# A change to a kernel

A Trainium2 kernel in Tile for eight cores. Each change is traced through the code before it is run; then its result is given, and at the end why.

## The inputs

From the reference program:

~~~python
D_MODEL = 1024
BATCH = 1
SEQ = 512
DEPTH = 1
CHUNK = 64
PLE_DIM = 256
HEAD_DIM = 64
SWA_HEADS = 8
SWA_KV_HEADS = 2
SWA_GROUP = SWA_HEADS // SWA_KV_HEADS
WINDOW = 128
SWA_BLOCK = WINDOW
FOX_HEADS = 8
FOX_BLOCK = 128
D_FF = 4 * D_MODEL
N_BRANCH = 2
RMS_EPS = 1e-6
SWA_Q = SWA_HEADS * HEAD_DIM
SWA_KV = SWA_KV_HEADS * HEAD_DIM
FOX_W = FOX_HEADS * HEAD_DIM
GATE_W = N_BRANCH * D_MODEL
SPLIT_POINTS = tuple(np.cumsum([SWA_Q, SWA_KV, SWA_KV, FOX_W, FOX_W, FOX_W, FOX_HEADS]).tolist())
D_IN = SPLIT_POINTS[-1] + GATE_W
kernel_name = "hybrid_swa_sink_fox_gated_block"
_drawn_inputs = setup_float32
def setup_float32(seed: int = 0) -> dict:
    key = jax.random.key(0)
    ks = jax.random.split(key, 18)
    def dense(k, fan_in, fan_out):
        return jax.random.normal(k, (DEPTH, fan_in, fan_out), jnp.float32) * fan_in ** -0.5
    def gain(k, shape):
        return 1.0 + 0.02 * jax.random.normal(k, shape, jnp.float32)
    return {
        "x": jax.random.normal(ks[0], (BATCH, SEQ, D_MODEL), jnp.float32),
        "p": jax.random.normal(ks[1], (DEPTH, BATCH, SEQ, PLE_DIM), jnp.float32),
        "g_mix": gain(ks[2], (DEPTH, D_MODEL)),
        "w_in": dense(ks[3], D_MODEL, D_IN),
        "b_forget": 3.0 + 0.5 * jax.random.normal(ks[4], (DEPTH, FOX_HEADS), jnp.float32),
        "swa_sinks": 0.5 * jax.random.normal(ks[5], (DEPTH, SWA_HEADS), jnp.float32),
        "w_br_swa": dense(ks[6], SWA_Q, D_MODEL),
        "w_br_fox": dense(ks[7], FOX_W, D_MODEL),
        "w_mix_out": dense(ks[8], D_MODEL, D_MODEL),
        "g_mlp": gain(ks[9], (DEPTH, D_MODEL)),
        "w_ff1": dense(ks[10], D_MODEL, D_FF),
        "w_ff2": dense(ks[11], D_FF, D_MODEL),
        "g_ple": gain(ks[12], (DEPTH, D_MODEL)),
        "w_ple_gate": dense(ks[13], D_MODEL, D_MODEL),
        "w_ple_proj": dense(ks[14], PLE_DIM, D_MODEL),
        "g_final": gain(ks[15], (D_MODEL,)),
    }
def setup_float32(seed=0):
    import zlib
    import numpy as np
    out = dict(_drawn_inputs(seed))
    spreads = {}
    factors = {'g_mix': 7.913,
     'swa_sinks': 8.0,
     'g_mlp': 9.432,
     'g_ple': 200.0,
     'g_final': 23.847,
     'p': 8.0,
     'w_ple_gate': 8.0,
     'w_ple_proj': 8.0}
    for name, (base, spread) in spreads.items():
        noise = np.random.default_rng([zlib.crc32(name.encode()), seed]).standard_normal(out[name].shape)
        drawn = base * np.exp(spread * noise) if base else spread * noise
        out[name] = __import__('jax').numpy.asarray(drawn.astype(out[name].dtype))
    for name, factor in factors.items():
        out[name] = (out[name] * factor).astype(out[name].dtype)
    return out
def setup_inputs():
    return {k: jnp.asarray(v).astype(jnp.bfloat16) for k, v in setup_float32(0).items()}
~~~

## The kernel

This version passes the check below.

~~~python
import concourse.bass as bass
from concourse import mybir
from concourse.libnrt import PhysicalAddress, get_dma_mask_from_physical, logical_to_physical_core_id
from concourse.masks import make_identity
BF = mybir.dt.bfloat16
F16 = mybir.dt.float16
F32 = mybir.dt.float32
AF = mybir.ActivationFunctionType
ALU = mybir.AluOpType
AX = mybir.AxisListType
ET = mybir.EngineType
ALL8 = ("core_a", "core_b", "hbm")
GROUPS = [list(range(8))]
EPS = 1e-6
NEG = -1e30
LNEXP = "natural_log_exp_and_others"
SIGM = "sigmoid_and_others"
def input_shard_spec():
    return {
        "p": (None, None, ALL8, None),
        "x": (None, ALL8, None),
        "b_forget": (None, ALL8),
        "swa_sinks": (None, ALL8),
        "w_ff1": (None, None, ALL8),
        "w_ff2": (None, ALL8, None),
    }
def kernel(tc, ins, outs):
    nc = tc.nc
    with (
        tc.sbuf_pool(name="sb", bufs=1) as sb,
        tc.sbuf_pool(name="wk", bufs=3) as wk,
        tc.psum_pool(name="ps", bufs=1) as pp,
        tc.manual_schedule(engines={ET.PE, ET.Activation, ET.DVE, ET.SP}),
    ):
        body(tc, nc, ins, outs[0], sb, wk, pp)
def body(tc, nc, ins, out, sb, wk, pp):
    V, S, G, T, D = nc.vector, nc.scalar, nc.gpsimd, nc.tensor, nc.sync
    def psA(name, dt=F32, shape=(128, 512)):
        return pp.tile(list(shape), dt, name=name, tag="A", bufs=4)
    def psB(name, dt=F32, shape=(128, 512)):
        return pp.tile(list(shape), dt, name=name, tag="B", bufs=2)
    def psC(name, dt=F32, shape=(128, 512)):
        return pp.tile(list(shape), dt, name=name, tag="C", bufs=2)
    def after(later, earlier):
        tc.add_manual_dep(later.ins, earlier.ins.name,
                          mybir.DependencyInfo(mybir.DependencyClass.Sync, mybir.DependencyReason.DATA),
                          reason="order of loads")
        return later
    S.preload_act_table_set(LNEXP)
    xo = sb.tile([64, 1024], BF, name="xo")
    S.dma_start(out=xo[:], in_=ins["x"][0])
    w_in = ins["w_in"][0].rearrange("(k p) n -> p k n", p=128)
    wf8 = sb.tile([128, 8, 8], BF, name="wf8")
    S.dma_start(out=wf8[:], in_=w_in[:, :, 2304:2312])
    graw = sb.tile([8, 4, 128], BF, name="graw")
    gnames = ("g_mix", "g_mlp", "g_ple", "g_final")
    def load_g(i):
        src = ins[gnames[i]][:] if i == 3 else ins[gnames[i]][0]
        return (S if i == 0 else D).dma_start(out=graw[:, i, :], in_=src.rearrange("(k p) -> k p", p=128))
    load_g(0)
    bfo = sb.tile([128, 1], BF, name="bfo")
    S.dma_start(out=bfo[:], in_=ins["b_forget"][:, :].to_broadcast([128, 1]))
    wbr = sb.tile([128, 8, 1024], BF, name="wbr", tag="big16")
    def load_br(h):
        D.dma_start(out=wbr[0:64, h:h + 2, :], in_=ins["w_br_swa"][0, h * 64:(h + 2) * 64].rearrange("(h d) n -> d h n", d=64))
        D.dma_start(out=wbr[64:128, h:h + 2, :], in_=ins["w_br_fox"][0, h * 64:(h + 2) * 64].rearrange("(h d) n -> d h n", d=64))
    pid = D.partition_id()
    QA, QB, KA, KB = (sb.tile([128, 512], F16, name=nm) for nm in ("QA", "QB", "KA", "KB"))
    sph = sb.tile([128, 4, 128], F16, name="sph")
    vz = sb.tile([128, 4, 3, 64], F16, name="vz")
    sinkc = sb.tile([128, 1], BF, name="sinkc")
    wq = sb.tile([128, 8, 128], BF, name="wq")
    wkk = sb.tile([128, 8, 128], BF, name="wkk")
    wv = sb.tile([128, 8, 128], BF, name="wv")
    wf = sb.tile([128, 8, 1], BF, name="wf")
    wg = sb.tile([128, 8, 256], BF, name="wg")
    kv = (pid // 4) * 64
    D.dma_start(out=wq[:, :, 0:64], in_=w_in[:, :, bass.ds(pid * 64, 64)])
    D.dma_start(out=wq[:, :, 64:128], in_=w_in[:, :, bass.ds(pid * 64 + 768, 64)])
    D.dma_start(out=wkk[:, :, 0:64], in_=w_in[:, :, bass.ds(kv + 512, 64)])
    D.dma_start(out=wkk[:, :, 64:128], in_=w_in[:, :, bass.ds(pid * 64 + 1280, 64)])
    zero = sb.tile([128, 512], BF, name="zero")
    V.memset(zero[:], 0.0)
    slopes = sb.tile([128, 8], F32, name="slopes")
    for h in range(8):
        V.memset(slopes[:, h:h + 1], 2.0 ** (-(h + 1)))
    islopes = sb.tile([128, 8], F32, name="islopes")
    for h in range(8):
        V.memset(islopes[:, h:h + 1], 2.0 ** (h + 1))
    pid_s = S.partition_id()
    myslope = sb.tile([128, 1], F32, name="myslope")
    S.copy(myslope[:], slopes[:, bass.ds(pid_s, 1)])
    myislope = sb.tile([128, 1], F32, name="myislope")
    S.copy(myislope[:], islopes[:, bass.ds(pid_s, 1)])
    onesb = sb.tile([128, 128], BF, name="onesb")
    V.memset(onesb[:], 1.0)
    eps = sb.tile([128, 1], F32, name="eps")
    V.memset(eps[:], EPS)
    ramp = sb.tile([128, 32], BF, name="ramp")
    V.tensor_tensor_scan(ramp[:], onesb[:, 0:32], zero[:, 0:32], 0.0, op0=ALU.add, op1=ALU.add)
    rampT = sb.tile([128, 32], BF, name="rampT")
    V.transpose(rampT[:], ramp[:])
    idb = sb.tile([128, 128], BF, name="idb")
    V.memset(idb[:], 0.0)
    for i in range(4):
        r = slice(32 * i, 32 * i + 32)
        V.tensor_tensor(idb[r, r], ramp[r, :], rampT[r, :], op=ALU.is_equal)
    def warm(n, w=512, ps=None):
        t = (ps or psB)("warm")
        for _ in range(n):
            T.matmul(t[:, 0:w], zero[:, 0:128], zero[:, 0:w], start=True, stop=True)
    warm(40, 64)
    xops = [psA("xops", BF, (128, 4, 64)) for _ in range(2)]
    for k in range(8):
        T.transpose(xops[k // 4][:, k % 4, :], xo[:, k * 128:(k + 1) * 128], idb[0:64, 0:64])
    gps = psC("gps", BF, (128, 4, 8))
    gT = sb.tile([128, 32], F32, name="gT")
    T.transpose(gps[:, 0, :], graw[:, 0, :], idb[0:8, 0:8])
    V.tensor_copy(gT[:, 0:8], gps[:, 0, :])
    def gB(i, k0, k1, w=64):
        return gT[:, 8 * i + k0:8 * i + k1].unsqueeze(2).to_broadcast([128, k1 - k0, w])
    def rstd_tail(sp, nm):
        ln = sb.tile([128, 64], F32, name="ln" + nm)
        S.activation(ln[:], sp[:], AF.Ln, bias=eps[:], scale=1.0 / 1024)
        r = sb.tile([128, 64], F32, name="r" + nm)
        S.activation(r[:], ln[:], AF.Exp, scale=-0.5)
        return r
    def stat_mm(sp, sq, k0, k1):
        for k in range(k0, k1):
            T.matmul(sp[:], onesb[:], sq[:, k, :], start=k == 0, stop=k == 7)
    H = ((0, 4), (4, 8))
    UA = ((0, 1), (1, 2), (2, 4), (4, 6), (6, 8))
    PIECES = ((0, 1), (1, 3), (3, 8))
    def norm_mul(nm, hg, r, pieces):
        u = []
        for i, (a, b) in enumerate(pieces):
            t = sb.tile([128, b - a, 64], F16, name=f"{nm}{i}")
            last = V.tensor_tensor(t[:], hg[:, a:b, :], r[:].unsqueeze(1).to_broadcast([128, b - a, 64]), op=ALU.mult)
            u.append(t)
        return u, last
    def gather_u(u, nm, tag, pieces):
        res = []
        for i, (a, b) in enumerate(pieces):
            t = sb.tile([128, b - a, 8, 64], F16, name=f"{nm}{i}", tag=f"{tag}{i}")
            with tc.collective(replica_groups=GROUPS, shared_outs=[t[:]], sems=1, stream=f"{nm}{i}") as cc:
                (recv,) = cc.sems
                inc = cc.remote_dma_broadcast_einops(t[:], u[i][:], remote_sem=recv, repeat="R p k f -> S p k R f")
                cc.wait_inc(recv, inc, acquire=[t[:]])
            res += [t[:, k] for k in range(b - a)]
        return res
    sq1 = sb.tile([128, 8, 64], BF, name="sq1")
    xg = sb.tile([128, 8, 64], F32, name="xg")
    ssp1 = psC("ssp1", F32, (128, 64))
    for i, (a, b) in enumerate(H):
        S.activation(sq1[:, a:b], xops[i][:], AF.Square)
        V.tensor_tensor(xg[:, a:b], xops[i][:], gB(0, a, b), op=ALU.mult)
        warm(1 if i else 3, 128)
        stat_mm(ssp1, sq1, a, b)
    r1 = rstd_tail(ssp1, "1")
    S.copy(wf[:], wf8[:, :, bass.ds(pid_s, 1)])
    xT = sb.tile([128, 8, 64], BF, name="xT")
    for i, (a, b) in enumerate(H):
        S.copy(xT[:, a:b], xops[i][:])
    u1, last_u1 = norm_mul("u1", xg, r1, UA)
    warm(20, 128)
    ua = gather_u(u1, "ua", "ua", UA)
    def load_w(t, ap, k0, k1, dep=None):
        r = ap.rearrange("(k p) n -> p k n", p=128)
        i = D.dma_start(out=t[:, k0:k1, :], in_=r[:, k0:k1, :])
        if dep is not None:
            after(i, dep)
    after(D.dma_start(out=wv[:, :, 0:64], in_=w_in[:, :, bass.ds(kv + 640, 64)]), last_u1)
    D.dma_start(out=wv[:, :, 64:128], in_=w_in[:, :, bass.ds(pid * 64 + 1792, 64)])
    D.dma_start(out=sinkc[:], in_=ins["swa_sinks"][:, :].to_broadcast([128, 1]))
    for i in range(2):
        D.dma_start(out=wg[:, i * 4:i * 4 + 4, :], in_=w_in[:, i * 4:i * 4 + 4, bass.ds(pid * 256 + 2312, 256)])
    for i in range(1, 4):
        load_g(i)
    po = sb.tile([64, 256], BF, name="po")
    D.dma_start(out=po[:], in_=ins["p"][0, 0])
    for h in range(0, 8, 2):
        load_br(h)
    wmix = sb.tile([128, 8, 1024], BF, name="wmix")
    for k in range(0, 5):
        load_w(wmix, ins["w_mix_out"][0], k, k + 1)
    tri = sb.tile([128, 512], F16, name="tri")
    G.memset(tri[:], 1.0)
    G.affine_select(out=tri[:], in_=tri[:], compare_op=ALU.is_ge, fill=0.0, base=0,
                    pattern=[[1, 512]], channel_multiplier=-1)
    cmask = sb.tile([128, 128], BF, name="cmask")
    G.memset(cmask[:], 0.0)
    G.affine_select(out=cmask[:], in_=cmask[:], compare_op=ALU.is_ge, fill=NEG, base=0,
                    pattern=[[-1, 128]], channel_multiplier=1)
    dist = sb.tile([128, 256], F32, name="dist")
    G.iota(dist[:], [[-1, 256]], base=128, channel_multiplier=1, allow_small_or_imprecise_dtypes=True)
    idh = sb.tile([128, 128], F16, name="idh")
    V.tensor_copy(idh[:], idb[:])
    idq = sb.tile([128, 128], F16, name="idq")
    V.tensor_scalar(idq[:], idb[:], 1.0 / 256, None, op0=ALU.mult)
    dmask = sb.tile([128, 257], BF, name="dmask")
    V.scalar_tensor_tensor(dmask[:, 0:256], dist[:], -1.0, dist[:], op0=ALU.mult, op1=ALU.min)
    V.memset(dmask[0:64, 192:256], NEG)
    V.memset(dmask[64:128, 0:64], NEG)
    dslope = sb.tile([128, 128], BF, name="dslope")
    V.tensor_scalar(dslope[:], idb[:], myslope[:], None, op0=ALU.mult)
    losel = sb.tile([64, 1], F32, name="losel")
    V.memset(losel[:], 0.0)
    V.memset(losel[0:2, :], -1.0)
    V.memset(losel[0:1, :], 0.0)
    V.memset(sph[:], 0.0)
    G.memset(QB[0:64, :], 0.0)
    G.memset(QB[0:3, :], 1.0)
    G.memset(QA[64:128, :], 0.0)
    G.memset(KA[64:128, :], 0.0)
    G.memset(vz[:, :, 1, :], 0.0)
    LAND = ((1, 2), (2, 3), (3, 5), (5, 7), (7, 8))
    land = [sb.tile([64, b - a, 1024], BF, name=f"land{a}") for a, b in LAND]
    for t in land:
        G.memset(t[:], 0.0)
    qp = psA("qp")
    kp = psA("kp")
    def qk_mm(w, p, k0, k1):
        for k in range(k0, k1):
            T.matmul(p[:], w[:, k, :], ua[k], start=k == 0, stop=k == 7)
    def f_mm():
        for t in range(4):
            for k in range(8):
                T.matmul(fps[:, t:t + 1], ua[k][:, 2 * t:2 * t + 2, :], wf[:, k, :], start=k == 0, stop=k == 7)
    vps = {}
    def v_mm(i):
        p = psB("vps", F32, (128, 2, 128))
        for t in range(2):
            for k in range(8):
                T.matmul(p[:, t, :], ua[k][:, 4 * i + 2 * t:4 * i + 2 * t + 2, :], wv[:, k, :], start=k == 0, stop=k == 7)
        vps[i] = p
    def evac_half(eng, t, p, r, sc=1.0):
        r = slice(64 * r, 64 * r + 64)
        if eng is S:
            S.activation(t[r, :], p[r, :], AF.Copy, scale=sc)
        else:
            V.tensor_scalar(t[r, :], p[r, :], sc, None, op0=ALU.mult)
    fps = psC("fps", F32, (128, 4))
    lf, na, sp = (sb.tile([128, 4], F32, name=nm) for nm in ("lf", "na", "sp"))
    def sp_in():
        V.tensor_scalar(lf[:], fps[:], bfo[:], None, op0=ALU.add)
        V.scalar_tensor_tensor(na[:], lf[:], -1.0, lf[:], op0=ALU.mult, op1=ALU.min)
    def sp_act():
        S.activation(na[:], na[:], AF.Exp)
        S.activation(na[:], na[:], AF.Ln, bias=1.0)
    def sp_hi():
        V.scalar_tensor_tensor(sp[:], lf[:], 0.0, na[:], op0=ALU.min, op1=ALU.subtract)
        V.tensor_scalar(sph[:, :, 0:2], sp[:].unsqueeze(2).to_broadcast([128, 4, 2]), -1.0, None, op0=ALU.mult)
        V.scalar_tensor_tensor(sph[:, :, 2], sp[:], -1.0, sph[:, :, 0], op0=ALU.mult, op1=ALU.subtract)
    def v_out(eng, i):
        (S.copy if eng is S else V.tensor_copy)(vz[:, 2 * i:2 * i + 2, 0:3:2, :],
                                                vps[i][:].rearrange("p t (h d) -> p t h d", h=2))
    cps = psC("cps")
    chi = sb.tile([64, 512], F16, name="chi")
    def dec_mm():
        for t in range(4):
            T.matmul(cps[:, t * 128:512], sph[:, t, :], tri[:, 0:512 - t * 128], start=t == 0, stop=t == 3)
    def c_hi():
        S.copy(chi[:], cps[0:64, :])
    def c_lo():
        V.scalar_tensor_tensor(KB[0:64, :], chi[:], losel[:], cps[0:64, :], op0=ALU.mult, op1=ALU.add)
    oTs = []
    def oT_init(i):
        t = psC("oT")
        T.matmul(t[:, 256 * i:256 * i + 256], zero[:, 0:128], zero[:, 0:256], start=True, stop=False, skip_group_check=True)
        oTs.append(t)
    oS = sb.tile([128, 512], F16, name="oS")
    gsend = sb.tile([128, 2, 512], F16, name="gsend")
    class Unit:
        def __init__(self, half, n):
            self.half, self.n = half, n
            self.kb0 = (n - 1 if n else 0) if half == 0 else 0
            self.nk = n + 1 - self.kb0
            self.w = self.nk * 128
        def scores(self):
            qs = slice(self.n * 128, (self.n + 1) * 128)
            ks = slice(self.kb0 * 128, (self.n + 1) * 128)
            w = self.w
            s = self.s = psA("s")
            if self.half == 0:
                T.matmul(s[:, 0:w + 1], dslope[:], dmask[:, 256 - w:257], start=True, stop=False)
                T.matmul(s[:, 0:w], QA[:, qs], KA[:, ks], start=False, stop=True)
                self.we = w + 1
            else:
                T.matmul(s[:, 0:w], QB[:, qs], KB[:, ks], start=True, stop=False)
                T.matmul(s[:, w - 128:w], idb[:], cmask[:], start=False, stop=True)
                self.we = w
        def rmax(self):
            self.nm = wk.tile([128, 1], F32, name="nm", bufs=6)
            V.tensor_reduce(self.nm[:], self.s[:, 0:self.we], axis=AX.X, op=ALU.max, negate=True)
        def exp(self):
            self.P = wk.tile([128, 513], F16, name="P", bufs=6)
            self.rs = wk.tile([128, 1], F32, name="rs", bufs=6)
            S.activation(self.P[:, 0:self.we], self.s[:, 0:self.we], AF.Exp, bias=self.nm[:], accum_out=self.rs[:])
        def recip(self):
            self.rc = wk.tile([128, 1], F32, name="rc", bufs=8)
            V.reciprocal(self.rc[:], self.rs[:])
        def diag(self, eng):
            self.dr = wk.tile([128, 128], F16, name="dr", bufs=8)
            eng.tensor_scalar(self.dr[:], idh[:], self.rc[:], None, op0=ALU.mult)
        def trans(self):
            self.pt = psB("pt")
            for j in range(self.nk):
                T.matmul(self.pt[:, j * 128:(j + 1) * 128], self.P[:, j * 128:(j + 1) * 128], self.dr[:], start=True, stop=True)
        def evac(self, eng):
            self.PT = wk.tile([128, 512], F16, name="PT", bufs=8)
            (S.copy if eng is S else V.tensor_copy)(self.PT[:, 0:self.w], self.pt[:, 0:self.w])
        def pv(self):
            h, n = self.half, self.n
            for j in range(self.nk):
                T.matmul(oTs[n // 2][:, n * 128:(n + 1) * 128], vz[:, self.kb0 + j, h:h + 2, :],
                         self.PT[:, j * 128:(j + 1) * 128], start=False, stop=False, skip_group_check=True)
    gall = sb.tile([128, 2, 8, 64], F16, name="gall")
    def gate_act(b, gp):
        r = S.activation(gsend[:, b, :], gp[:], AF.Sigmoid)
        dst = gall[:, b]
        with tc.collective(replica_groups=GROUPS, shared_outs=[dst], sems=1, stream=f"g{b}") as cc:
            (recv,) = cc.sems
            inc = cc.remote_dma_broadcast_einops(dst, gsend[:, b, :], remote_sem=recv, rearrange="R p (S f) -> S p R f")
            cc.wait_inc(recv, inc, acquire=[dst])
        return r
    A = [Unit(0, n) for n in range(4)]
    B = [Unit(1, n) for n in range(4)]
    oT_init(0)
    gp = [None, None]
    def gate_part(b, k0, k1):
        if gp[b] is None:
            gp[b] = psA("gp")
        for k in range(k0, k1):
            T.matmul(gp[b][:], wg[:, k, b * 128:(b + 1) * 128], ua[k], start=k == 0, stop=k == 7)
    qk_mm(wkk, kp, 0, 1)
    qk_mm(wq, qp, 0, 1)
    qk_mm(wq, qp, 1, 2)
    qk_mm(wkk, kp, 1, 2)
    qk_mm(wq, qp, 2, 4)
    qk_mm(wkk, kp, 2, 4)
    qk_mm(wkk, kp, 4, 6)
    qk_mm(wq, qp, 4, 6)
    f_mm()
    qk_mm(wq, qp, 6, 8)
    sp_in()
    qk_mm(wkk, kp, 6, 8)
    sp_act()
    evac_half(V, QB, qp, 1, 0.125)
    evac_half(S, QA, qp, 0, 0.125)
    v_mm(1)
    sp_hi()
    V.tensor_scalar(dmask[:, 256:257], sinkc[:], myislope[:], None, op0=ALU.mult)
    evac_half(S, KB, kp, 1)
    evac_half(V, KA, kp, 0)
    dec_mm()
    v_out(S, 1)
    A[0].scores()
    A[3].scores()
    c_hi()
    A[0].rmax()
    A[2].scores()
    A[3].rmax()
    v_mm(0)
    A[0].exp()
    c_lo()
    A[3].exp()
    A[0].recip()
    A[2].rmax()
    B[3].scores()
    v_out(S, 0)
    A[3].recip()
    B[2].scores()
    A[0].diag(V)
    A[3].diag(G)
    A[2].exp()
    A[1].scores()
    B[3].rmax()
    A[0].trans()
    oT_init(1)
    A[0].evac(S)
    gate_part(0, 0, 2)
    A[2].recip()
    B[2].rmax()
    B[3].exp()
    A[2].diag(G)
    A[3].trans()
    A[1].rmax()
    gate_part(0, 2, 4)
    B[2].exp()
    A[3].evac(V)
    A[0].pv()
    B[0].scores()
    B[3].recip()
    A[2].trans()
    B[3].diag(V)
    A[1].exp()
    A[3].pv()
    B[2].recip()
    B[1].scores()
    B[2].diag(V)
    B[3].trans()
    A[2].evac(S)
    B[0].rmax()
    gate_part(1, 0, 2)
    B[1].rmax()
    B[0].exp()
    A[1].recip()
    B[3].evac(V)
    B[1].exp()
    gate_part(1, 2, 4)
    A[1].diag(G)
    S.preload_act_table_set(SIGM)
    B[2].trans()
    B[1].recip()
    B[1].diag(V)
    A[2].pv()
    B[0].recip()
    A[1].trans()
    B[2].evac(V)
    gate_part(1, 4, 6)
    B[0].diag(G)
    A[1].evac(V)
    B[1].trans()
    B[2].pv()
    B[1].evac(S)
    B[0].trans()
    A[1].pv()
    B[3].pv()
    B[0].evac(V)
    B[1].pv()
    B[0].pv()
    last_o = V.tensor_copy(oS[:, 256:512], oTs[1][:, 256:512])
    gate_part(1, 6, 8)
    last_o = V.tensor_copy(oS[:, 0:256], oTs[0][:, 0:256])
    oall = sb.tile([128, 8, 64], F16, name="oall")
    with tc.collective(replica_groups=GROUPS, shared_outs=[oall[:]], sems=1, stream="o") as cc:
        (recv,) = cc.sems
        inc = cc.remote_dma_broadcast_einops(oall[:], oS[:], remote_sem=recv, rearrange="R p (S f) -> S p R f")
        cc.wait_inc(recv, inc, acquire=[oall[:]])
    gate_part(0, 4, 6)
    last_g = gate_act(1, gp[1])
    gate_part(0, 6, 8)
    last_g = gate_act(0, gp[0])
    S.preload_act_table_set(LNEXP)
    for k in range(5, 8):
        load_w(wmix, ins["w_mix_out"][0], k, k + 1, {5: last_o, 6: last_g}.get(k))
    mp = []
    def mp_init(i):
        a, b = H[i]
        p = psB("mp", F32, (128, 4, 64))
        T.matmul(p[:], idb[:], xT[:, a:b, :], start=True, stop=False, skip_group_check=True)
        mp.append(p)
    gps = psC("gps2", BF, (128, 3, 8))
    for i in range(3):
        T.transpose(gps[:, i, :], graw[:, 1 + i, :], idb[0:8, 0:8])
    V.tensor_copy(gT[:, 8:32], gps[:])
    mp_init(0)
    t1 = sb.tile([128, 8, 64], F16, name="t1")
    t2 = sb.tile([128, 8, 64], F16, name="t2")
    mixed = sb.tile([128, 8, 64], F16, name="mixed")
    for a, b in H:
        ya = psA("ya", F32, (128, 4, 64))
        yb = psA("yb", F32, (128, 4, 64))
        for m in range(a, b):
            ms = slice(m * 128, (m + 1) * 128)
            for h in range(8):
                T.matmul(ya[:, m - a, :], wbr[0:64, h, ms], oall[0:64, h, :], start=h == 0, stop=h == 7)
                T.matmul(yb[:, m - a, :], wbr[64:128, h, ms], oall[64:128, h, :], start=h == 0, stop=h == 7)
        def by_core(t):
            return t.rearrange("p (r b) f -> p r b f", b=2)
        gv = gall[:].rearrange("p b r f -> p r b f")
        for e in (slice(1, 2), slice(0, 1)) if a == 0 else (slice(0, 2),):
            for t, y, c in ((t1, ya, 0), (t2, yb, 4)):
                V.tensor_tensor(by_core(t[:, a:b])[:, :, e], by_core(y[:])[:, :, e],
                                gv[:, c + a // 2:c + b // 2, e], op=ALU.mult)
        V.tensor_tensor(mixed[:, a:b], t1[:, a:b], t2[:, a:b], op=ALU.add)
    mp_init(1)
    def proj64(p, w, src, k0, k1, m0=0, m1=8):
        for m in range(m0, m1):
            for k in range(k0, k1):
                T.matmul(p[:, m - m0, :], w[:, k, m * 128:(m + 1) * 128], src[:, k, :], start=k == k0, stop=k == k1 - 1)
    w1 = sb.tile([128, 8, 512], BF, name="w1")
    for k in range(0, 8, 2):
        load_w(w1, ins["w_ff1"][0], k, k + 2, last_g if k == 0 else None)
    def mix_mm(i, k0, k1):
        a, b = H[i]
        for m in range(a, b):
            for k in range(k0, k1):
                T.matmul(mp[i][:, m - a, :], wmix[:, k, m * 128:(m + 1) * 128], mixed[:, k, :], start=False, stop=False,
                         skip_group_check=True)
    h1 = sb.tile([128, 8, 64], F16, name="h1")
    hg1 = sb.tile([128, 8, 64], F32, name="hg1")
    sq2 = sb.tile([128, 8, 64], BF, name="sq2")
    ssp2 = psC("ssp2", F32, (128, 64))
    mix_mm(0, 0, 4)
    mix_mm(1, 0, 4)
    mix_mm(0, 4, 6)
    mix_mm(1, 4, 6)
    mix_mm(0, 6, 8)
    mix_mm(1, 6, 8)
    pops = psC("pops", BF, (128, 2, 64))
    for k in range(2):
        T.transpose(pops[:, k, :], po[:, k * 128:(k + 1) * 128], idb[0:64, 0:64])
    for i, (a, b) in enumerate(H):
        S.activation(sq2[:, a:b], mp[i][:], AF.Square)
        V.tensor_tensor(hg1[:, a:b], mp[i][:], gB(1, a, b), op=ALU.mult)
        stat_mm(ssp2, sq2, a, b)
        warm(8 if i else 1, ps=psA)
    r2 = rstd_tail(ssp2, "2")
    u2, last_u2 = norm_mul("u2", hg1, r2, PIECES)
    for i, (a, b) in enumerate(H):
        S.copy(h1[:, a:b], mp[i][:])
    poT = sb.tile([128, 2, 64], BF, name="poT")
    V.tensor_copy(poT[:], pops[:])
    ub = gather_u(u2, "ub", "ub", PIECES)
    w2 = sb.tile([128, 4, 1024], BF, name="w2")
    for k in range(4):
        load_w(w2, ins["w_ff2"][0], k, k + 1, last_u2 if k == 0 else None)
    wproj = sb.tile([128, 2, 1024], BF, name="wproj")
    load_w(wproj, ins["w_ple_proj"][0], 0, 2)
    wple = sb.tile([128, 8, 1024], BF, name="wple", tag="big16")
    for k in range(8):
        load_w(wple, ins["w_ple_gate"][0], k, k + 1)
    aT = sb.tile([128, 4, 512], F16, name="aT")
    fp = [psA("fp") for _ in range(4)]
    for k0, k1 in PIECES[:-1]:
        for m in range(4):
            for k in range(k0, k1):
                T.matmul(fp[m][:], w1[:, k, m * 128:(m + 1) * 128], ub[k], start=k == 0, stop=False)
    for m in range(4):
        for k in range(PIECES[-1][0], 8):
            T.matmul(fp[m][:], w1[:, k, m * 128:(m + 1) * 128], ub[k], start=False, stop=k == 7)
        rl = wk.tile([128, 512], F16, name="rl")
        S.activation(rl[:], fp[m][:], AF.Relu, scale=1.0 / 16)
        V.tensor_tensor(aT[:, m, :], rl[:], rl[:], op=ALU.mult)
    CH = [(0, 2), (2, 4), (4, 6), (6, 7), (7, 8)]
    recvs = []
    h2 = sb.tile([128, 8, 64], F16, name="h2")
    hg2 = sb.tile([128, 8, 64], F32, name="hg2")
    sq3 = sb.tile([128, 8, 64], BF, name="sq3")
    ssp3 = psC("ssp3", F32, (128, 64))
    def ff2_mm(dp, m, k0, k1, t0=0, t1=512):
        for k in range(k0, k1):
            T.matmul(dp[:], w2[:, k, m * 128:(m + 1) * 128], aT[:, k, t0:t1], start=k == 0, stop=k == 3)
    def ff2_chunk(c):
        a, b = CH[c]
        n = b - a
        ds_ = wk.tile([128, n, 512], F16, name=f"ds{n}", bufs=3 if n == 2 else 2)
        if c == 4:
            for i, (f, t0) in enumerate(((V.tensor_copy, 0), (S.copy, 256))):
                dp = psA("dp", F32, (128, 256))
                ff2_mm(dp, a, 0, 4, t0, t0 + 256)
                f(ds_[:, 0, t0:t0 + 256], dp[:])
        elif c == 0:
            dps = [psA("dp") for _ in range(2)]
            for k0, k1 in ((0, 3), (3, 4)):
                for m in range(2):
                    ff2_mm(dps[m], m, k0, k1)
            V.tensor_copy(ds_[:, 0, :], dps[0][:])
            S.copy(ds_[:, 1, :], dps[1][:])
        else:
            for m in range(a, b):
                dp = psA("dp")
                ff2_mm(dp, m, 0, 4)
                if m % 2 or m == 6:
                    S.copy(ds_[:, m - a, :], dp[:])
                else:
                    V.tensor_copy(ds_[:, m - a, :], dp[:])
        dr_ = wk.tile([128, 8, n, 64], F16, name=f"drr{n}", bufs=3 if n == 2 else 2)
        with tc.collective(replica_groups=GROUPS, shared_outs=[dr_[:]], sems=1, stream=f"d{c}") as cc:
            (recv,) = cc.sems
            inc = cc.remote_dma_broadcast_einops(dr_[:], ds_[:], remote_sem=recv, rearrange="R p m (S f) -> S p R m f")
            cc.wait_inc(recv, inc, acquire=[dr_[:]])
        recvs.append(dr_)
    def sum_chunk_dve(c):
        a, b = CH[c]
        src = recvs[c]
        n = 8
        while n > 2:
            n //= 2
            t = wk.tile([128, n, b - a, 64], F16, name=f"tree{n}", bufs=1)
            V.tensor_tensor(t[:], src[:, 0:n], src[:, n:2 * n], op=ALU.add)
            src = t
        s1 = wk.tile([128, b - a, 64], F32, name="tree1", bufs=1)
        V.tensor_tensor(s1[:], src[:, 0], src[:, 1], op=ALU.add)
        V.scalar_tensor_tensor(h2[:, a:b, :], s1[:], 256.0, h1[:, a:b, :], op0=ALU.mult, op1=ALU.add)
        S.activation(sq3[:, a:b], h2[:, a:b], AF.Square)
    def sum_chunk(c):
        a, b = CH[c]
        sp2 = psB("sp2", F32, (128, b - a, 64))
        if c == 4:
            T.matmul(sp2[:], idq[:], h1[:, a:b, :], start=True, stop=False)
        for r in range(8):
            T.matmul(sp2[:], idh[:], recvs[c][:, r, :, :], start=r == 0 and c < 4, stop=r == 7)
        if c == 4:
            S.activation(sq3[:, a:b], sp2[:], AF.Square, scale=256.0)
            V.tensor_scalar(h2[:, a:b, :], sp2[:], 256.0, None, op0=ALU.mult)
            return
        V.scalar_tensor_tensor(h2[:, a:b, :], sp2[:], 256.0, h1[:, a:b, :], op0=ALU.mult, op1=ALU.add)
        S.activation(sq3[:, a:b], h2[:, a:b], AF.Square)
    for c in range(5):
        ff2_chunk(c)
        if c == 2:
            sum_chunk_dve(0)
    for c in range(1, 4):
        sum_chunk(c)
    V.tensor_tensor(hg2[:, 0:4], h2[:, 0:4], gB(2, 0, 4), op=ALU.mult)
    sum_chunk(4)
    V.tensor_tensor(hg2[:, 4:8], h2[:, 4:8], gB(2, 4, 8), op=ALU.mult)
    stat_mm(ssp3, sq3, 0, 7)
    warm(1)
    stat_mm(ssp3, sq3, 7, 8)
    pjp = psC("pjp", F32, (128, 8, 64))
    for m in range(8):
        for k in range(2):
            T.matmul(pjp[:, m, :], wproj[:, k, m * 128:(m + 1) * 128], poT[:, k, :], start=k == 0, stop=k == 1)
    pj = sb.tile([128, 8, 64], F16, name="pj")
    warm(2)
    r3 = rstd_tail(ssp3, "3")
    S.preload_act_table_set(SIGM)
    u3 = sb.tile([128, 8, 64], F16, name="u3")
    for a, b in ((0, 2), (2, 4), (4, 8)):
        V.tensor_tensor(u3[:, a:b], hg2[:, a:b], r3[:].unsqueeze(1).to_broadcast([128, b - a, 64]), op=ALU.mult)
    V.tensor_copy(pj[:], pjp[:])
    th3 = sb.tile([128, 8, 64], F16, name="th3")
    ad = sb.tile([128, 8, 64], F16, name="ad")
    h3 = sb.tile([128, 8, 64], F16, name="h3")
    hg3 = sb.tile([128, 8, 64], BF, name="hg3")
    sq4 = sb.tile([128, 8, 64], BF, name="sq4")
    ssp4 = psC("ssp4", F32, (64, 1))
    PARTS = ((0, 3), (3, 6), (6, 8))
    lps = []
    for a, b in PARTS:
        lp = psA("lp", F32, (128, b - a, 64))
        if a == 0:
            T.matmul(lp[:], zero[:, 0:128], zero[:, 0:(b - a) * 64], start=True, stop=False, skip_group_check=True)
            for k in range(8):
                for m in range(a, b):
                    T.matmul(lp[:, m - a, :], wple[:, k, m * 128:(m + 1) * 128], u3[:, k, :], start=False, stop=False,
                             skip_group_check=True)
        else:
            proj64(lp, wple, u3, 0, 8, a, b)
        lps.append(lp)
    KS = 5
    ops = [psB("op", BF, (64, KS * 128)), psB("op", BF, (64, (8 - KS) * 128))]
    def th(i):
        a, b = PARTS[i]
        S.activation(th3[:, a:b], lps[i][:], AF.Sigmoid)
    def ad_(i):
        a, b = PARTS[i]
        V.tensor_tensor(ad[:, a:b], th3[:, a:b], pj[:, a:b], op=ALU.mult)
    def h3_(i):
        a, b = PARTS[i]
        V.tensor_tensor(h3[:, a:b], ad[:, a:b], h2[:, a:b], op=ALU.add)
    def hg_(eng, i):
        a, b = PARTS[i]
        eng.tensor_tensor(hg3[:, a:b], h3[:, a:b], gB(3, a, b), op=ALU.mult)
    def sq_(eng, i):
        a, b = PARTS[i]
        if eng is S:
            S.activation(sq4[:, a:b], h3[:, a:b], AF.Square)
        else:
            eng.tensor_tensor(sq4[:, a:b], h3[:, a:b], h3[:, a:b], op=ALU.mult)
    th(0)
    ad_(0)
    h3_(0)
    th(1)
    hg_(G, 0)
    sq_(S, 0)
    ad_(1)
    th(2)
    h3_(1)
    S.preload_act_table_set(LNEXP)
    hg_(G, 1)
    ad_(2)
    sq_(V, 1)
    h3_(2)
    sq_(V, 2)
    hg_(V, 2)
    def op_(k):
        t, o = ops[k // KS], k % KS * 128
        T.transpose(t[:, o:o + 128], hg3[:, k, :], idb[:])
    for a, b in ((0, 3), (3, 8)):
        for k in range(a, b):
            T.matmul(ssp4[:], sq4[:, k, :], onesb[:, 0:1], start=k == 0, stop=k == 7)
        if a == 0:
            warm(1)
        for k in range(a, b):
            op_(k)
    r4 = sb.tile([64, 1], F32, name="r4")
    ln4 = sb.tile([64, 1], F32, name="ln4")
    S.activation(ln4[:], ssp4[:], AF.Ln, bias=eps[0:64], scale=1.0 / 1024)
    S.activation(r4[:], ln4[:], AF.Exp, scale=-0.5)
    ob = sb.tile([64, 1024], BF, name="ob")
    S.activation(ob[:, KS * 128:], ops[1][:], AF.Copy, scale=r4[:])
    V.tensor_scalar(ob[:, 0:KS * 128], ops[0][:], r4[:], None, op0=ALU.mult)
    D.dma_start(out=out[0, 0:64], in_=ob[:])
    with tc.collective(replica_groups=GROUPS, shared_outs=[t[:] for t in land], sems=5, stream="z") as cc:
        for arm in tc.SwitchCoreId([ET.Pool], n=256):
            rank = arm.logical % 8
            def phys(r):
                return logical_to_physical_core_id(arm.logical - rank + r, arm.node_id_4)
            to = PhysicalAddress.from_phys(phys(0), node_id=arm.node_id_4)
            for i, (a, b) in enumerate(LAND):
                if a <= rank < b:
                    cc.remote_dma(land[i][:, rank - a, :], ob[:], remote_sem=cc.sems[i], pid=to.pnc, routing_id=to.rid,
                                  dma_engine_mask=get_dma_mask_from_physical(arm.pa.phys, to.phys))
            if rank == 0:
                cc.wait_entry_barrier(synchronizes=[t[:] for t in land])
                for i, (a, b) in enumerate(LAND):
                    n = sum(get_dma_mask_from_physical(phys(r), to.phys).bit_count() for r in range(a, b))
                    cc.wait_inc(cc.sems[i], n, acquire=[land[i][:]])
    for i, (a, b) in enumerate(LAND):
        (D if i % 2 else S).dma_start(out=out[0, a * 64:b * 64].rearrange("(r p) f -> p r f", p=64), in_=land[i][:])
~~~

## The check

Each version is built for the chip and then run in the instruction-level simulator with its race detector on. The run must end, and the outputs must be finite and agree with the reference within bounds. A version can fail by a data race, a semaphore race, a deadlock, NaN or inf, wrong values, a read of memory that it has not written, or a refusal by the build. The simulator fills memory that was never written with NaN and refuses most reads of bytes that still belong to an earlier tile. Tile gives a tile its slot at its first write; tiles of one tag take their slots in the order in which the code first writes them, while other ready work may be reordered; a deadlock over slots is found when the kernel is built.

## Change 1, to the kernel above

~~~diff
--- before.py
+++ after.py
@@ -56,10 +56,10 @@
     gnames = ("g_mix", "g_mlp", "g_ple", "g_final")
     def load_g(i):
         src = ins[gnames[i]][:] if i == 3 else ins[gnames[i]][0]
-        return (S if i == 0 else D).dma_start(out=graw[:, i, :], in_=src.rearrange("(k p) -> k p", p=128))
+        return (S if i < 2 else D).dma_start(out=graw[:, i, :], in_=src.rearrange("(k p) -> k p", p=128))
     load_g(0)
+    load_g(1)
     bfo = sb.tile([128, 1], BF, name="bfo")
-    S.dma_start(out=bfo[:], in_=ins["b_forget"][:, :].to_broadcast([128, 1]))
     wbr = sb.tile([128, 8, 1024], BF, name="wbr", tag="big16")
     def load_br(h):
         D.dma_start(out=wbr[0:64, h:h + 2, :], in_=ins["w_br_swa"][0, h * 64:(h + 2) * 64].rearrange("(h d) n -> d h n", d=64))
@@ -89,9 +89,6 @@
         V.memset(islopes[:, h:h + 1], 2.0 ** (h + 1))
     pid_s = S.partition_id()
     myslope = sb.tile([128, 1], F32, name="myslope")
-    S.copy(myslope[:], slopes[:, bass.ds(pid_s, 1)])
-    myislope = sb.tile([128, 1], F32, name="myislope")
-    S.copy(myislope[:], islopes[:, bass.ds(pid_s, 1)])
     onesb = sb.tile([128, 128], BF, name="onesb")
     V.memset(onesb[:], 1.0)
     eps = sb.tile([128, 1], F32, name="eps")
@@ -115,8 +112,9 @@
         T.transpose(xops[k // 4][:, k % 4, :], xo[:, k * 128:(k + 1) * 128], idb[0:64, 0:64])
     gps = psC("gps", BF, (128, 4, 8))
     gT = sb.tile([128, 32], F32, name="gT")
-    T.transpose(gps[:, 0, :], graw[:, 0, :], idb[0:8, 0:8])
-    V.tensor_copy(gT[:, 0:8], gps[:, 0, :])
+    for i in range(2):
+        T.transpose(gps[:, i, :], graw[:, i, :], idb[0:8, 0:8])
+    V.tensor_copy(gT[:, 0:16], gps[:, 0:2, :])
     def gB(i, k0, k1, w=64):
         return gT[:, 8 * i + k0:8 * i + k1].unsqueeze(2).to_broadcast([128, k1 - k0, w])
     def rstd_tail(sp, nm):
@@ -157,6 +155,9 @@
         warm(1 if i else 3, 128)
         stat_mm(ssp1, sq1, a, b)
     r1 = rstd_tail(ssp1, "1")
+    S.copy(myslope[:], slopes[:, bass.ds(pid_s, 1)])
+    myislope = sb.tile([128, 1], F32, name="myislope")
+    S.copy(myislope[:], islopes[:, bass.ds(pid_s, 1)])
     S.copy(wf[:], wf8[:, :, bass.ds(pid_s, 1)])
     xT = sb.tile([128, 8, 64], BF, name="xT")
     for i, (a, b) in enumerate(H):
@@ -169,12 +170,13 @@
         i = D.dma_start(out=t[:, k0:k1, :], in_=r[:, k0:k1, :])
         if dep is not None:
             after(i, dep)
-    after(D.dma_start(out=wv[:, :, 0:64], in_=w_in[:, :, bass.ds(kv + 640, 64)]), last_u1)
+    after(D.dma_start(out=bfo[:], in_=ins["b_forget"][:, :].to_broadcast([128, 1])), last_u1)
+    (D.dma_start(out=wv[:, :, 0:64], in_=w_in[:, :, bass.ds(kv + 640, 64)]))
     D.dma_start(out=wv[:, :, 64:128], in_=w_in[:, :, bass.ds(pid * 64 + 1792, 64)])
     D.dma_start(out=sinkc[:], in_=ins["swa_sinks"][:, :].to_broadcast([128, 1]))
     for i in range(2):
         D.dma_start(out=wg[:, i * 4:i * 4 + 4, :], in_=w_in[:, i * 4:i * 4 + 4, bass.ds(pid * 256 + 2312, 256)])
-    for i in range(1, 4):
+    for i in range(2, 4):
         load_g(i)
     po = sb.tile([64, 256], BF, name="po")
     D.dma_start(out=po[:], in_=ins["p"][0, 0])
@@ -450,10 +452,6 @@
         p = psB("mp", F32, (128, 4, 64))
         T.matmul(p[:], idb[:], xT[:, a:b, :], start=True, stop=False, skip_group_check=True)
         mp.append(p)
-    gps = psC("gps2", BF, (128, 3, 8))
-    for i in range(3):
-        T.transpose(gps[:, i, :], graw[:, 1 + i, :], idb[0:8, 0:8])
-    V.tensor_copy(gT[:, 8:32], gps[:])
     mp_init(0)
     t1 = sb.tile([128, 8, 64], F16, name="t1")
     t2 = sb.tile([128, 8, 64], F16, name="t2")
@@ -498,6 +496,9 @@
     mix_mm(1, 4, 6)
     mix_mm(0, 6, 8)
     mix_mm(1, 6, 8)
+    gps = psC("gps2", BF, (128, 2, 8))
+    for i in range(2):
+        T.transpose(gps[:, i, :], graw[:, 2 + i, :], idb[0:8, 0:8])
     pops = psC("pops", BF, (128, 2, 64))
     for k in range(2):
         T.transpose(pops[:, k, :], po[:, k * 128:(k + 1) * 128], idb[0:64, 0:64])
@@ -510,6 +511,7 @@
     u2, last_u2 = norm_mul("u2", hg1, r2, PIECES)
     for i, (a, b) in enumerate(H):
         S.copy(h1[:, a:b], mp[i][:])
+    V.tensor_copy(gT[:, 16:32], gps[:])
     poT = sb.tile([128, 2, 64], BF, name="poT")
     V.tensor_copy(poT[:], pops[:])
     ub = gather_u(u2, "ub", "ub", PIECES)
~~~

### Trace

1. The diff, hunk by hunk.
 a. `load_g` now issues i<2 from ScalarE; `load_g(1)` is added early and the early `bfo` load goes. Buffers: `graw` row 1, `bfo`.
 b. The copies into `myslope` and `myislope` leave their early place; (d) puts them back.
 c. `gps` gets two transposes, and `V.tensor_copy(gT[:, 0:16], gps[:, 0:2, :])` fills 16 columns. PSUM tag C.
 d. The slope copies now follow `r1 = rstd_tail(ssp1, "1")`.
 e. `bfo` loads from SP with a dependency on `last_u1`; `wv` follows it without one; the late loop covers i=2,3.
 f. The old `gps2` block (three transposes and a copy) before `mp_init(0)` is removed.
 g. A new `gps2` (128,2,8) with two transposes comes after `mix_mm(1, 6, 8)`, just before `pops`. PSUM tag C.
 h. `V.tensor_copy(gT[:, 16:32], gps[:])` comes after `norm_mul("u2", ...)` and the `h1` copies.

2. Hunk a and c, `graw`. Row 1 is written by the ScalarE-issued DMA; the transpose of i=1 reads `graw[:, 1, :]`, and Tile places the semaphore. Are gT columns 8..15 still those of g_mlp? The transpose for i lands in `gps[:, i, :]`, so columns 8i..8i+7 hold gain i; `gB(1, ...)` reads 8..15. Shapes: 2x8 = 16 elements per partition on each side, the same form as the removed 3x8 into 24. Bytes: 2x8 bf16 = 32 bytes, within one bank. These are transposes, which do not accumulate, so sharing the bank is harmless.

3. Hunk b and d. Readers of `myslope`: `V.tensor_scalar(dslope[:], idb[:], myslope[:], ...)`, after `gather_u(u1, ...)`. Readers of `myislope`: the `dmask[:, 256:257]` line, later still. The name `myslope` is still made by `sb.tile` at its old place and `myislope` before its copy. Both writes precede their reads. `slopes` and `islopes` are filled by the memsets on VectorE well before. Closed.

4. Hunk e, `bfo`. The reader is `V.tensor_scalar(lf[:], fps[:], bfo[:], ...)` in `sp_in()`. Could the dependency close a cycle? The DMA waits for `last_u1`, a VectorE instruction earlier than `sp_in`; `last_u1` needs `r1` and `xg`, neither of which needs `bfo`. The SP queue has only loads for later use behind it. No cycle. `wv` merely comes after `bfo` on SP; its reader `v_mm` gets its data wait from Tile. The loads of rows 2 and 3 precede the new transposes in the text.

5. Hunk c on slots of tag C (`bufs=2`). First writes in order: `gps`, `ssp1`, `fps`, `cps`, `oT`(0), `oT`(1). `gps` is read last by the early VectorE copy, which waits only on its two transposes. `ssp1` then takes the other slot and `fps` takes that of `gps`. `cps` needs the slot of `ssp1`, read last by the Ln in `rstd_tail`. `oT`(0) needs the slot of `fps`, read by `sp_in`, and `oT`(1) that of `cps`, read by `c_hi` and `c_lo`, both placed before `oT_init(1)`. Unchanged and sound.

6. Hunk g on the same tag, next stretch. `ssp2 = psC("ssp2", F32, (128, 64))` is called before the `mix_mm` lines, but a slot is given at first write. First writes after the two `oT`: `gps2` (transpose), `pops` (transpose), then `ssp2` (`stat_mm(ssp2, sq2, a, b)`, k=0). The two `oT` slots free at the two `last_o` copies, so `gps2` takes one and `pops` the other.

7. Does `ssp2` get a slot? It is the third tile of a two-slot tag, so one of the following must happen first.
 - `gps2` released: its last reader is `V.tensor_copy(gT[:, 16:32], gps[:])`.
 - `pops` released: its last reader is `V.tensor_copy(poT[:], pops[:])`, two lines further on.
 In the former text `gps2` was copied right after its transposes, before `mp_init(0)`, so its slot was free when `ssp2` came; only `pops` was held across the norm.

8. Where do those two copies sit on VectorE? The engine is listed in `tc.manual_schedule(engines={ET.PE, ET.Activation, ET.DVE, ET.SP})`, and the hand-interleaved text is its order. The VectorE sequence is: `hg1[:, 0:4]`, `hg1[:, 4:8]`, three `norm_mul` multiplies for `u2`, then the `gT[:, 16:32]` copy, then the `poT` copy. The PSUM page of the Trainium skill states that VectorE's queue is strict FIFO, so a copy behind a waiting multiply cannot overtake it.

9. Following the chain: the first `norm_mul` multiply reads `r2`; `r2` is the Exp of `ln2`; the Ln reads `sp[:]`, which is `ssp2`; `ssp2` is written by `stat_mm` on TensorE, whose k=0 matmul waits for a C slot; both C slots await copies behind that multiply. The cycle is `stat_mm` → `gT` copy → `norm_mul` → `rstd_tail` → `stat_mm`.

10. Is there a way out? A third C slot: `bufs=2` is fixed in `psC`. Another order: the copy itself needs only the transposes, so a scheduler free to pull it ahead of the multiplies would break the cycle, but DVE is among the manually scheduled engines. `pops` offers nothing, since its copy comes even later. Nor does `ssp2` get its slot at the early `psC` call, and if it did, `pops` would lack one while `gps2` stayed held: with `ssp2` and `gps2` in the slots, TensorE would block at the `pops` transposes ahead of `stat_mm`, a cycle again.

11. The remaining place: `gB(2, ...)` and `gB(3, ...)` read columns 16..31 after the new copy in the text, so values would be right if it ran.

12. Weighing: hunks a to e close. The three-tile hold on tag C closes a wait cycle through VectorE's fixed order on every run, and slot cycles are found when the kernel is built. The forecast is a deadlock over the PSUM slots of tag C at `stat_mm(ssp2, ...)`; the only doubt is whether the manual order binds the VectorE copy.

Verdict before the run: it deadlocks (chance of passing: 5 in 100).

### Result

The version deadlocked.

~~~text
concourse.bass_interp.DeadlockException: Deadlock detected!
Tile ssp2_852 (needed by I-925, InstMatmult from kernel.py::128) is waiting for a slot of tag 'C' of pool 'ps' (bufs=2); all of that tag's slots are held by gps2_917, pops_920.
If the tiles on a line above must be live at the same time, raise bufs= for their tag or give some of them another tag.
Core 0, ins I-926, InstMatmult from kernel.py::128 deadlocked waiting for instruction I-925, InstMatmult from kernel.py::128 to start in instruction I-926
Core 0, ins I-927, InstMatmult from kernel.py::128 deadlocked waiting for instruction I-926, InstMatmult from kernel.py::128 to start in instruction I-927
Core 0, ins I-930, InstMatmult from kernel.py::108 deadlocked waiting for instruction I-928, InstMatmult from kernel.py::128 to start in instruction I-930
Core 0, ins I-933, InstMatmult from kernel.py::128 deadlocked waiting for instruction I-930, InstMatmult from kernel.py::108 to start in instruction I-933
Core 0, ins I-938, InstMatmult from kernel.py::108 deadlocked waiting for instruction I-930, InstMatmult from kernels/tile_own_0
~~~

## Trying a fix

Steps 6 to 9 found this fault: `ssp2_852`, needed by I-925, waits on tag C (`bufs=2`) held by `gps2_917` and `pops_920`. The late `gT[:, 16:32]` copy of hunk h is the line at fault; it belongs before the `hg1` products, right behind its transposes.

~~~diff
--- before.py
+++ after.py
@@ -500,4 +500,5 @@
     for i in range(2):
         T.transpose(gps[:, i, :], graw[:, 2 + i, :], idb[0:8, 0:8])
+    V.tensor_copy(gT[:, 16:32], gps[:])
     pops = psC("pops", BF, (128, 2, 64))
     for k in range(2):
@@ -512,5 +513,4 @@
     for i, (a, b) in enumerate(H):
         S.copy(h1[:, a:b], mp[i][:])
-    V.tensor_copy(gT[:, 16:32], gps[:])
     poT = sb.tile([128, 2, 64], BF, name="poT")
     V.tensor_copy(poT[:], pops[:])
~~~

The copy now needs only the two transposes and precedes the `hg1` multiplies on VectorE, so `gps2` frees its slot before `stat_mm` needs one; `pops` alone stays held until after the norm, as in the passing kernel. Columns 16 to 31 are disjoint from columns 8 to 15, which `gB(1, ...)` reads. No tile is added. The remaining risk is a fault in the moved loads that the deadlock hid, and it looks small. Chance of passing: 93 in 100.

The patched version passed the check.

The run confirms the cause and that the moved loads hid no second fault; the patched version was not run on a chip. The patch cures the fault and keeps the rest of the change. It gives up the copy's place behind the norm: the `hg1` products now follow it on VectorE. Between those products and `norm_mul` is another place the code allows. Hunks a to e were not tested alone.

## Why change 1 failed

The deciding rule, a slot at first write, is in the check's text; the limit of two is in `psC`. Two holders may stand before `ssp2` only if one of them is freed by an instruction that neither needs `ssp2` nor stands, in its engine's order, behind one that does. The `gT` copy itself needs only its transposes; its place behind the `norm_mul` multiplies closed the cycle. The passing kernel met this: it also held `pops` across the norm, but copied `gps2` out right after its transposes, before `mp_init(0)`.

On a chip. The build stops while the instructions are being ordered, so no program exists and nothing reaches a chip.

The trace in hindsight. Steps 6 to 9 decided it and hold. Step 5 is false in its order, "`cps`, `oT`(0), `oT`(1)", and in the slots that it gives to `fps`, `cps` and `oT`(0): `oT_init(0)` stands before `qk_mm`, `f_mm` and `dec_mm`, so the first writes run `gps`, `ssp1`, `oT`(0), `fps`, `cps`, `oT`(1). `oT`(0) takes the slot of `gps`, `fps` that of `ssp1`, `cps` that of `fps` and `oT`(1) that of `cps`. Its finding, that this stretch does not block, still holds, and the pass of the patched version bears it out. Step 4 says that the SP queue has "only loads for later use behind it"; SP's stores to `out` at the end are behind it too, and `last_u1` needs none of them, so its finding holds. Step 12's doubt, whether the manual order binds the VectorE copy, is settled by the stop itself.

To carry over. When the last reader of a tile is moved later, list the tiles of its tag by first write. For each tile that finds all `bufs` slots held, check that one holder's last reader waits for that tile's first write neither by data nor through its engine's order.
